# A change to a kernel

A Trainium2 kernel in raw Bass. Each change is traced through the code before it is run; then its result is given, and at the end why.

## The inputs

From the reference program:

~~~python
D_MODEL = 1024
BATCH = 1
SEQ = 128
DEPTH = 1
DEC_BATCH = 1
DEC_SEQ = 1024
PAST_LEN = 128
GRID_W = 64
D_RWKV = 512
HEAD_SIZE = 64
N_HEADS_RWKV = D_RWKV // HEAD_SIZE
D_DECAY_LORA = 64
D_ICLR_LORA = 64
D_GATE_LORA = 128
N_DIR = 2
GN_EPS = 64e-5
D_POOL = D_MODEL - D_RWKV
POOL_WINDOWS = (2, 4, 8, 16)
N_POOL_GROUPS = len(POOL_WINDOWS)
POOL_GROUP = D_POOL // N_POOL_GROUPS
N_EXPERTS = 16
CAPACITY_FACTOR = 2
D_EXPERT = 2 * D_MODEL
N_MOD = 6
RMS_EPS = 1e-6
OFF_K = D_RWKV
OFF_V = 2 * D_RWKV
OFF_G = 3 * D_RWKV
OFF_W = OFF_G + D_GATE_LORA
OFF_A = OFF_W + N_DIR * D_DECAY_LORA
OFF_POOL = OFF_A + N_DIR * D_ICLR_LORA
D_IN = OFF_POOL + D_POOL
kernel_name = 'hybrid_rwkv7_pool_ecmoe_diffusion_step'
_drawn_inputs = setup_inputs
def setup_inputs(seed: int = 0) -> dict:
    key = jax.random.key(seed)
    ks = jax.random.split(key, 32)
    f32 = jnp.float32
    L = DEPTH
    D = D_MODEL
    def nrm(k, shape, s):
        return jax.random.normal(k, shape, f32) * s
    return {
        'x_prompt': nrm(ks[0], (BATCH, SEQ, D), 1.0),
        'x_sample': nrm(ks[1], (DEC_BATCH, DEC_SEQ, D), 1.0),
        'state_rwkv': nrm(ks[2], (DEC_BATCH, L, N_DIR, N_HEADS_RWKV, HEAD_SIZE, HEAD_SIZE), 0.3),
        'c': nrm(ks[3], (DEC_BATCH, D), 1.0),
        'c_ctx': nrm(ks[4], (D,), 1.0),
        'norm1': 1.0 + nrm(ks[5], (L, D), 0.05),
        'norm2': 1.0 + nrm(ks[6], (L, D), 0.05),
        'norm_f': 1.0 + nrm(ks[7], (D,), 0.05),
        'ada_w': nrm(ks[8], (L, D, N_MOD * D), 0.5 * D ** -0.5),
        'ada_b': nrm(ks[9], (L, N_MOD * D), 0.05),
        'w_in': nrm(ks[10], (L, D, D_IN), D ** -0.5),
        'mu_shift': 0.5 + nrm(ks[11], (L, OFF_POOL), 0.1),
        'w0': -1.0 + nrm(ks[12], (L, N_DIR, D_RWKV), 0.5),
        'w_up': nrm(ks[13], (L, N_DIR, D_DECAY_LORA, D_RWKV), 0.1 * D_DECAY_LORA ** -0.5),
        'a0': nrm(ks[14], (L, N_DIR, D_RWKV), 0.5),
        'a_up': nrm(ks[15], (L, N_DIR, D_ICLR_LORA, D_RWKV), 0.1 * D_ICLR_LORA ** -0.5),
        'g_up': nrm(ks[16], (L, D_GATE_LORA, D_RWKV), D_GATE_LORA ** -0.5),
        'k_k': 0.85 + nrm(ks[17], (L, D_RWKV), 0.05),
        'k_a': 1.0 + nrm(ks[18], (L, D_RWKV), 0.05),
        'r_k': nrm(ks[19], (L, D_RWKV), 0.1),
        'ln_x_w': 1.0 + nrm(ks[20], (L, D_RWKV), 0.05),
        'ln_x_b': nrm(ks[21], (L, D_RWKV), 0.02),
        'pool_w': nrm(ks[22], (L, N_POOL_GROUPS, POOL_GROUP, POOL_GROUP), POOL_GROUP ** -0.5),
        'pool_scale': 1.0 + nrm(ks[23], (L, D_POOL), 0.05),
        'w_out': nrm(ks[24], (L, D, D), D ** -0.5),
        'w_router': nrm(ks[25], (L, D, N_EXPERTS), D ** -0.5),
        'w1': nrm(ks[26], (L, N_EXPERTS, D, D_EXPERT), D ** -0.5),
        'w3': nrm(ks[27], (L, N_EXPERTS, D, D_EXPERT), D ** -0.5),
        'w2': nrm(ks[28], (L, N_EXPERTS, D_EXPERT, D), D_EXPERT ** -0.5),
    }
def setup_inputs(seed=0):
    import zlib
    import numpy as np
    out = dict(_drawn_inputs(seed))
    spreads = {}
    factors = {'state_rwkv': 8.0,
     'norm2': 5.346,
     'w_up': 3.528,
     'ln_x_w': 8.0,
     'ln_x_b': 8.0,
     'pool_scale': 5.295}
    for name, (base, spread) in spreads.items():
        noise = np.random.default_rng([zlib.crc32(name.encode()), seed]).standard_normal(out[name].shape)
        drawn = base * np.exp(spread * noise) if base else spread * noise
        out[name] = __import__('jax').numpy.asarray(drawn.astype(out[name].dtype))
    for name, factor in factors.items():
        out[name] = (out[name] * factor).astype(out[name].dtype)
    return out
~~~

## The kernel

This version passes the check below. Parts that the changes do not touch are left out, as marked.

~~~python
from contextlib import ExitStack
import numpy as np
import concourse.bass as bass
from concourse import mybir
ALU = mybir.AluOpType
ACT = mybir.ActivationFunctionType
AXX = mybir.AxisListType.X
F32 = mybir.dt.float32
U32 = mybir.dt.uint32
ds = bass.ds
P = 128
D = 1024
KT = D // P
SEQ, DEC = 128, 1024
NTOK = SEQ + DEC
# ... lines 16 to 20 left out
CT = DR // P
NPROJ = 19
NZ = 15
T_R, T_K, T_V, T_G, T_W, T_A, T_POOL = 0, 4, 8, 12, 13, 14, 15
CH = 64
NCH = NTOK // CH
LEVELS = 6
WINDOWS = (2, 4, 8, 16)
# ... lines 29 to 31 left out
CAP_P = 2 * SEQ // NE
# ... lines 33 to 36 left out
PIECE = NTOK // 3
PCOLS = {}
# ... lines 39 to 65 left out
class Signals:
    def __init__(self, sem, steps):
        self.sem, self.steps, self.at = sem, steps, 0
# ... lines 69 to 72 left out
class Chain:
    def __init__(self, eng, sem, base=0):
        self.eng, self.sem, self.base, self.n = eng, sem, base, 0
    def __call__(self, ins):
        ins.then_inc(self.sem, 1)
        self.n += 1
        self.eng.wait_ge(self.sem, self.base + self.n)
def project_phase(nc, st, io, keep):
# ... lines 81 to 111 left out
    banks = [st.enter_context(nc.psum_tensor(f"front_bank{i}", [P, 512], F32)) for i in range(8)]
# ... lines 113 to 163 left out
    def _(eng):
        def load_ada(j):
            for h in range(2):
                if not isinstance(j, int) or j > 0:
                    eng.wait_ge(ada_used, 2 * j - 1 + h)
                if h == 0 and (not isinstance(j, int) or j >= NEARLY):
                    eng.dma_start(ada_b[0:1], io["ada_b"][ds(j * 512, 512)].unsqueeze(0)).then_inc(ada_in[0], 16)
# ... lines 171 to 205 left out
    def _(eng):
        def count(g):
            eng.dma_start(cnt[:], io["inv_cnt"][g].unsqueeze(0).to_broadcast([P, NTOK])).then_inc(cnt_in, 16)
# ... lines 209 to 213 left out
        for g, w in enumerate(WINDOWS):
            hi = w - 1 - w // 2
# ... lines 216 to 246 left out
    def _(eng):
# ... lines 248 to 328 left out
    def _(eng):
# ... lines 330 to 337 left out
        for g in range(3):
            ts = slice(g * XG, (g + 1) * XG)
            eng.wait_ge(sq_done, g + 1)
            eng.tensor_scalar(ss[:, 1, ts], ss[:, 0, ts], 1.0 / D, RMS_EPS, ALU.mult, ALU.add).then_inc(rms_v, 1)
            eng.wait_ge(rms_s, g + 1)
            eng.reciprocal(ss[:, 3, ts], ss[:, 2, ts]).then_inc(rms_v, 1)
# ... lines 344 to 357 left out
        n0, n1 = PCOLS["norm1"]
# ... lines 359 to 362 left out
        for k in range(0, KT, 2):
            for s, (lo, hi) in enumerate(((0, SEQ), (SEQ, NTOK))):
                eng.tensor_scalar(hT[:, k, lo:hi], hT[:, k, lo:hi], g1[:, k, s:s + 1], mod[:, k, s:s + 1],
                                  ALU.mult, ALU.add).then_inc(h_done_v, 1)
        def shift(m, b, sh):
# ... lines 368 to 375 left out
            eng.wait_ge(shift_chain, sh.base + sh.n)
# ... lines 377 to 379 left out
            eng.wait_ge(shift_chain, sh.base + sh.n)
            for lo, hi, g in ((0, SEQ, 0), (SEQ, NTOK, 1)):
                zz = z[:, m, lo:hi] if isinstance(m, int) else z[:, ds(m, 1), lo:hi].rearrange("p a c -> p (a c)")
                eng.tensor_tensor(zz, zz, nsum[:, lo + g:hi + g], ALU.add).then_inc(shift_chain, 1)
            sh.n += 2
            eng.wait_ge(shift_chain, sh.base + sh.n)
# ... lines 386 to 414 left out
    def _(eng):
# ... lines 416 to 492 left out
def scan_phase(nc, st, io, keep):
# ... lines 494 to 496 left out
    NB = NTOK // P
# ... lines 498 to 504 left out
    gt = sb("gt", [P, 2, PIECE])
    reset = sb("reset", [P, PIECE])
# ... lines 507 to 511 left out
    ht = sb("ht", [P, 2, NCH + 3])
# ... lines 513 to 524 left out
    banks = [st.enter_context(nc.psum_tensor(f"bank{i}", [P, 512], F32)) for i in range(8)]
    INV, G, Y_BANK, Z_BANK = banks[0:2], banks[2:6], banks[6], banks[7]
# ... lines 527 to 535 left out
    spread_v = sem("spread_v")
    job_p = sem("job_pe")
    par_v = sem("par_v")
    span_v = sem("span_v")
# ... lines 540 to 561 left out
    am_v = sem("am_v")
# ... lines 563 to 575 left out
    NCELL = CT * NB
    NPAIR = NCELL // 2
# ... lines 578 to 583 left out
        lo = 6 if lv % 2 else 2 if lv == 0 else 0
# ... lines 585 to 587 left out
        lo = 6 if lv % 2 else 2 if lv == 0 else 0
# ... lines 589 to 591 left out
    def place(keys, u, i):
        return 2 * i + sum(keys[v] == keys[u] for v in range(u))
    def x_place(lv, u, i):
        return place(SIDE[lv], u, i)
    def t_place(lv, u, c, i):
        if lv == 0:
            return c, 4 * i + u
        return side(lv, u, c), place(SIDE[lv], u, i)
    def tt_place(lv, u, c, i):
        if lv == 0:
            return c, place(SIDE[1], u, i)
        return side(lv, u, c), place([turns(lv, v) for v in range(4)], u, i)
    def mixed(keys):
        zero, one = ([u for u in range(4) if keys[u] == k] for k in range(2))
# ... lines 606 to 612 stand in the diff
        kh = s[:, 4 * NTOK:6 * NTOK].rearrange("p (d c) -> p d c", d=2)
        nb = s[:, 6 * NTOK:8 * NTOK].rearrange("p (d c) -> p d c", d=2)
        return kr, kh, nb
    def piece(c):
        return slice(c * PIECE, (c + 1) * PIECE)
    def squares(t):
        return bufs(t)[0][:, 0, 1] if t < 2 else kdt[:, 0]
    def head(t, name):
        lo = PCOLS["head"][0] + t * 10 + HP[name]
# ... lines 622 to 625 left out
    def cols(n, d, c):
        lo = where(n, d)[1] * P + c * CH
        return slice(lo, lo + CH)
# ... lines 629 to 635 left out
    def exists(n):
        return 0 <= n < NCELL
# ... lines 638 to 655 left out
    def jobs(p, k):
        found = []
        if p == -1:
            for lo, num, name, t in ((0, 1, "ks", 0), (1, 3, "w", 0), (4, 3, "a", 0), (7, 3, "kb", 0), (10, 3, "w", 1)):
                if lo <= k < lo + num:
                    found.append((name, t, k - lo))
        if p == 0 and 1 <= k < 4:
            found.append(("bonus", 0, k - 1))
        for t, base in PREP.items():
            r = p - base
            spots = {"ks": ((0, 0),), "w": ((0, 1), (0, 2), (0, 3)) if t > 1 else (), "a": ((1, 0), (1, 1), (1, 2)),
                     "kb": ((1, 3), (2, 0), (2, 1)), "bonus": ((3, 1), (3, 2), (3, 3))}
            for name, at in spots.items():
                if (r, k) in at:
                    found.append((name, t, at.index((r, k))))
        for t, base in NORM.items():
            r = p - base
            spots = {"mean": ((0, 2), (0, 3), (1, 0)), "var": ((1, 1), (1, 2), (2, 4)),
                     "gate": ((3, 4), (3, 4), (4, 4)) if t < 2 else ((3, 2), (3, 3), (3, 4))}
            for name, at in spots.items():
                for c in range(3):
                    if at[c] == (r, k):
                        found.append((name, t, c))
        if p == TAIL:
            found.append((("mean", "var", "gate")[k // 3], 3, k % 3))
        return found
    def spots_of(p):
        return {-1: 13, TAIL: 9}.get(p, SLOTS_JOB)
    taken = {}
    after = {}
    at_s = at_v = 0
    for p in range(-1, TAIL + 1):
        for k in range(spots_of(p)):
            after[(p, k)] = (at_s, at_v)
            for name, t, c in jobs(p, k):
# ... lines 691 to 693 left out
                elif name == "var":
                    at_s += 1
                    taken[(name, t, c)] = at_s
                elif name == "kb":
# ... lines 698 to 703 left out
    for p in range(-1, TAIL + 1):
        for k in range(spots_of(p)):
            for job in jobs(p, k):
                order_pe[job] = len(order_pe) + 1
    assert len(order_pe) == 7 * CT * 3 + CT
    def job_banks(p, k, job):
        if p == -1:
            return G[0:2] if k % 2 == 0 else G[2:4]
# ... lines 712 to 719 stand in the diff
        return job_banks(p, k, (name, t, c))
    block = st.enter_context(nc.Block())
    @block.sync
    def _(eng):
        eng.dma_start(reset[:], io["reset"][0:PIECE].unsqueeze(0).to_broadcast([P, PIECE])).then_inc(scan_in, 16)
        def load_up(t):
            if t > 0:
                eng.wait_ge(job_s, taken[("a", t - 1, 2)])
            for w, src in ((up_w, "w_up"), (up_a, "a_up")):
                eng.dma_start(w[:], io[src][:, t * P:(t + 1) * P]).then_inc(up_in, 16)
        def load_g(t):
            if t > 0:
                eng.wait_ge(job_v, taken[("gate", t - 1, 2)])
# ... lines 733 to 755 left out
        eng.wait_ge(job_v, taken[("bonus", 2, 2)])
# ... lines 757 to 765 left out
    def _(eng):
        def level(n, lv):
            p = n // 2
            if lv == 0:
                eng.wait_ge(am_v, n + 1)
            if lv >= 2:
                eng.wait_ge(x_pe, p * LEVELS + lv - 1)
            elif p > 0:
                eng.wait_ge(x_pe, (p - 1) * LEVELS + lv + 5)
            eng.tensor_tensor(scores(n % 2, lv), cell[:, n % 4, :, 2:8:4].rearrange("p h d c -> p d h c"),
                              lvl[:, :, lv].unsqueeze(2).to_broadcast([P, 2, 2, CH]), ALU.mult).then_inc(lm_p, 1)
        def begin_tt(n):
            eng.wait_ge(lm_p, 2 * (n // 2) * (LEVELS + 1) + 2 * (n % 2) + 1)
            s = lm[:, n % 2, 2:6]
            eng.tensor_tensor(s, s, eye.unsqueeze(1).to_broadcast([P, 4, CH]), ALU.add).then_inc(lm_p, 1)
        def kd(t, c):
            eng.wait_ge(rate_s, 3 * t + c + 1)
            eng.tensor_tensor(kdt[:, :, piece(c)], kdt[:, :, piece(c)],
                              z[:, T_K + t, piece(c)].unsqueeze(1).to_broadcast([P, 2, PIECE]), ALU.mult).then_inc(kd_p, 1)
        def kr(t, c):
            eng.wait_ge(exp_s, 3 * t + c + 1)
            buf = bufs(t)[0]
            for k, src in ((0, T_K), (1, T_R)):
                eng.tensor_tensor(buf[:, :, k, piece(c)], buf[:, :, k, piece(c)],
                                  z[:, src + t, piece(c)].unsqueeze(1).to_broadcast([P, 2, PIECE]), ALU.mult).then_inc(kr_p, 1)
        def bonus(t, c):
            eng.wait_ge(khnb_v, 3 * t + c + 1)
            x = kdt[:, 0, piece(c)]
            eng.tensor_tensor(x, x, kdt[:, 1, piece(c)], ALU.add).then_inc(bs_p, 1)
            eng.wait_ge(bs_p, 6 * t + 2 * c + 1)
# ... lines 796 to 802 stand in the diff
            eng.wait_ge(yn_p, 9 * t + 3 * c + 2)
            eng.tensor_tensor(y, y, z[:, T_R + t, piece(c)], ALU.add).then_inc(yn_p, 1)
        def between(p, q):
            for t, base in PREP.items():
                r = p - base
                if (r, q) in ((1, 4), (1, 5), (2, 0)):
                    kd(t, ((1, 4), (1, 5), (2, 0)).index((r, q)))
                if (r, q) in ((2, 4), (3, 0), (3, 2)):
                    kr(t, ((2, 4), (3, 0), (3, 2)).index((r, q)))
                if (r, q) in ((3, 2), (3, 4), (3, 5)):
# ... lines 813 to 819 stand in the diff
            level(n, 0)
            begin_tt(n)
        for n in range(2):
            level(n, 1)
        for c in range(3):
            bonus(0, c)
        for p in range(NPAIR):
            a = 2 * p
            between(p, 0)
            for q in range(1, 5):
# ... lines 830 to 832 left out
                between(p, q)
# ... lines 834 to 837 left out
            between(p, 5)
# ... lines 839 to 844 left out
    def _(eng):
        def sigma(t, c):
            kr, kh, _ = bufs(t)
            eng.wait_ge(job_p, order_pe[("w", t, c)])
            b = bank_of("w", t, c)
            eng.activation(kr[:, 0, 0, piece(c)], b[0][:, 0:PIECE], ACT.Sigmoid, bias=head(t, "w0f")).then_inc(job_s, 1)
            eng.activation(kh[:, 1, piece(c)], b[1][:, 0:PIECE], ACT.Sigmoid, bias=head(t, "w0b")).then_inc(job_s, 1)
        def rate(t, c):
            nb = bufs(t)[2]
            eng.wait_ge(job_p, order_pe[("a", t, c)])
            b = bank_of("a", t, c)
            for d, name in enumerate(("a0f", "a0b")):
                eng.activation(nb[:, d, piece(c)], b[d][:, 0:PIECE], ACT.Sigmoid, bias=head(t, name)).then_inc(job_s, 1)
            if t > 0:
                eng.wait_ge(job_v, taken[("bonus", t - 1, c)])
# ... lines 860 to 862 left out
        def square(t, c):
            if t > 1:
                eng.wait_ge(job_v, taken[("bonus", t - 1, 2)])
            eng.activation(squares(t)[:, piece(c)], z[:, T_K + t, piece(c)], ACT.Square,
                           scale=head(t, "k_k")).then_inc(square_s, 1)
        def root(name, t, c):
# ... lines 869 to 873 left out
            else:
                eng.activation(gt[:, (3 * t + c) % 2], b[0][:, 0:PIECE], ACT.Sqrt, bias=head(t, "eps")).then_inc(job_s, 1)
        def exps(t, c, half):
            kr, kh, _ = bufs(t)
            if half == 0:
                eng.wait_ge(span_v, 21 * t + 7 * c + 7)
# ... lines 880 to 883 left out
            else:
                eng.activation(kr[:, 1, 0, piece(c)], kr[:, 1, 0, piece(c)], ACT.Exp, scale=DECAY_C)
                eng.activation(kh[:, 0, piece(c)], kh[:, 0, piece(c)], ACT.Exp, scale=DECAY_C)
                eng.activation(kh[:, 1, piece(c)], kh[:, 1, piece(c)], ACT.Exp, scale=-DECAY_C).then_inc(exp_s, 1)
        def centres(t):
            eng.wait_ge(span_v, 21 * t + 17)
            if t > 1:
                eng.wait_ge(st_v, states_before(NB * (t - 1), 0))
            eng.activation(ec[:, t % 2], ht[:], ACT.Exp, scale=-DECAY_C).then_inc(ec_s, 1)
        def deviation(t, c):
# ... lines 894 to 897 left out
            eng.activation(gt[:, j % 2], z[:, T_K + t, piece(c)], ACT.Square, scale=HS ** -0.5).then_inc(sq_s, 1)
# ... lines 899 to 925 left out
        def take_tok(n):
            eng.wait_ge(tok_pe, n + 1)
            for g in range(2):
                ins = eng.activation(toks[:, n % 4, :, 4 * g:4 * g + 4].rearrange("p h s c -> p s h c"),
                                     G[g][:].rearrange("p (s h c) -> p s h c", s=4, h=2), ACT.Copy)
            ins.then_inc(tok_s, 1)
        def take_d(n):
            eng.wait_ge(d_pe, n + 1)
            eng.activation(toks[:, n % 4, :, 8:10].rearrange("p h s c -> p h (s c)"),
                           G[n % 2][:, 0:256].rearrange("p (h x) -> p h x", h=2), ACT.Copy).then_inc(d_s, 1)
        def take_y(n):
# ... lines 937 to 940 left out
            for d in range(2) if i else (0,):
                b = where(n, d)[1]
                ins = eng.activation(z[:, T_K + t, b * P:(b + 1) * P], Y_BANK[:, d * P:(d + 1) * P], ACT.Copy)
            ins.then_inc(y_s, 1)
        def spot(p, k):
            for name, t, c in jobs(p, k):
# ... lines 947 to 952 left out
        def between(p, q):
            for t, base in PREP.items():
                r = p - base
                if r == 0 and q <= 3:
                    square(t, q - 1)
                spots = ((2, 2), (2, 3), (2, 4), (2, 5), (3, 1), (3, 2))
                if (r, q) in spots:
                    j = spots.index((r, q))
                    if j == 0:
                        centres(t)
# ... lines 963 to 969 stand in the diff
            square(0, c)
        eng.wait_ge(par_v, 2)
        for k in range(10):
            spot(-1, k)
        for c in range(3):
# ... lines 975 to 979 left out
        for p in range(NPAIR):
# ... lines 981 to 985 left out
            for lv in range(1, LEVELS):
# ... lines 987 to 1000 left out
                between(p, lv)
# ... lines 1002 to 1010 left out
        for n in (NCELL - 2, NCELL - 1):
            take_wu(n)
        for n in (NCELL - 2, NCELL - 1):
# ... lines 1014 to 1021 left out
    @block.vector
    def _(eng):
        for c in range(2):
            eng.memset(INV[c][H[1 - c], 4 * CH:8 * CH], 0.0)
        eng.memset(ht[:], 0.0).then_inc(par_v, 1)
        eng.wait_ge(scan_in, 16)
# ... lines 1028 to 1068 stand in the diff
            k3 = kx.rearrange("p (b c x) -> p b c x", c=2, x=CH)
# ... lines 1070 to 1090 stand in the diff
            eng.wait_ge(ec_s, t + 1)
            if t > 1:
                eng.wait_ge(n_s, NB * (t - 1))
            for d in range(2):
                ins = eng.tensor_tensor(fc[:, s, d], ec[:, s, d, 0:NCH + 2], ec[:, s, d, 1:NCH + 3], ALU.mult)
            ins.then_inc(fc_v, 1)
        def masked(n):
            eng.wait_ge(ab_pe, n + 1)
            for h in range(2):
                ins = eng.tensor_tensor(cell[:, n % 4, h, 0:8].rearrange("p (d m k) c -> p d m (k c)", d=2, m=2),
                                        G[2 + h][:].rearrange("p (d m x) -> p d m x", d=2, m=2), mask, ALU.mult)
            ins.then_inc(am_v, 1)
        def take_x(p, lv):
            eng.wait_ge(x_pe, p * LEVELS + lv + 1)
            for r in range(2):
                ins = eng.tensor_tensor(xw[:, r], INV[r][:, 0:4 * CH].rearrange("p (j c) -> p j c", j=4),
                                        eye.unsqueeze(1).to_broadcast([P, 4, CH]), ALU.add)
            ins.then_inc(x_v, 1)
        def take_t(p, lv):
# ... lines 1110 to 1115 left out
            else:
                if p > 0:
                    eng.wait_ge(wu_pe, 2 * p)
                ins = eng.tensor_copy(tf[:, 1].rearrange("p j c -> p (j c)"), INV[1][:, 4 * CH:8 * CH])
            ins.then_inc(t_v, 1)
        def take_f(n):
            t, kr = n // NB, bufs(n // NB)[0]
# ... lines 1123 to 1129 left out
        def move_state(n, k):
# ... lines 1131 to 1144 left out
            for d in range(2):
# ... lines 1146 to 1148 left out
                ins = eng.scalar_tensor_tensor(out, Z_BANK[:, d * HS:(d + 1) * HS], fc[:, s, d, j:j + 1],
                                               mrn[:, n % 2, d, c, 2], ALU.mult, ALU.add)
            ins.then_inc(st_v, 1)
        def add_y(n):
# ... lines 1153 to 1159 left out
            for d in range(2) if i else (1,):
                b = where(n, d)[1]
                yb = z[:, T_K + t, b * P:(b + 1) * P]
                ins = eng.tensor_tensor(yb, yb, Y_BANK[:, d * P:(d + 1) * P], ALU.add)
            ins.then_inc(y_v, 1)
        def take_job(name, t, c):
# ... lines 1166 to 1172 left out
            yb = z[:, T_K + t, piece(c)]
            if name == "bonus":
                eng.wait_ge(kr_p, 6 * t + 2 * c + 2)
                ins = eng.tensor_tensor(z[:, T_R + t, piece(c)], b, z[:, T_V + t, piece(c)], ALU.mult)
            if name == "mean":
                ins = eng.scalar_tensor_tensor(yb, b, -1.0 / HS, yb, ALU.mult, ALU.add)
            if name == "gate":
                eng.wait_ge(yn_p, 9 * t + 3 * c + 3)
                ins = eng.tensor_tensor(z[:, T_R + t, piece(c)], yb, b, ALU.mult)
            ins.then_inc(job_v, 1)
# ... lines 1183 to 1206 stand in the diff
                              z[:, T_K + t, piece(c)].unsqueeze(1).to_broadcast([P, 2, PIECE]), ALU.mult).then_inc(kd_p, 1)
        def kr(t, c):
            eng.wait_ge(exp_s, 3 * t + c + 1)
            buf = bufs(t)[0]
            for k, src in ((0, T_K), (1, T_R)):
                eng.tensor_tensor(buf[:, :, k, piece(c)], buf[:, :, k, piece(c)],
# ... lines 1213 to 1226 stand in the diff
        for p in range(NPAIR):
            a = 2 * p
            old = (a - 2, a - 1) if p > 0 else ()
            new = (a + 2, a + 3) if p + 1 < NPAIR else ()
            take_t(p, 0)
            for lv in range(1, LEVELS):
                take_x(p, lv)
                if old:
                    if lv == 1:
                        take_f(old[0])
                    if lv == 2:
                        take_f(old[1])
                    if lv == 3:
# ... lines 1240 to 1245 stand in the diff
                if lv == 3:
                    if old:
                        add_y(old[0])
                    if new:
                        masked(new[0])
                if lv == 4:
# ... lines 1252 to 1254 left out
                    if new:
                        masked(new[1])
                    spot(p, 1)
                if lv == 5:
                    spot(p, 2)
                    if old:
# ... lines 1261 to 1267 stand in the diff
            move_state(n, 1)
            add_y(n)
# ... lines 1270 to 1276 stand in the diff
    def _(eng):
        def mm(out, a, b, start=True, stop=True):
            return eng.matmul(out, a, b, start=start, stop=stop, skip_group_check=True)
        def ready(t):
            eng.wait_ge(kr_p, 6 * t + 6)
            eng.wait_ge(khnb_v, 3 * t + 3)
        def ab(n):
            t = n // NB
            kr, kh, nb = bufs(t)
            ready(t)
            if n > 0:
                eng.wait_ge(am_v, n)
            if n % 2 == 0 and n >= 4:
                eng.wait_ge(n_s, n - 2)
            for d in range(2):
                for k, src in enumerate((kh, nb)):
                    for c in range(2):
                        for h in range(2):
                            cs = cols(n, d, c)
                            ins = mm(G[2 + h][H[c], d * 256 + k * P:d * 256 + (k + 1) * P], src[H[h], d, cs], kr[H[h], d, :, cs])
            ins.then_inc(ab_pe, 1)
        def tok(n):
            t = n // NB
            kr, kh, nb = bufs(t)
# ... lines 1301 to 1303 left out
            for s, (d, src) in enumerate(((0, "v"), (0, "kh"), (0, "nb"), (1, "v"), (1, "kh"), (1, "nb"), (0, "kk"), (1, "kk"))):
                lo = where(n, d)[1] * P
                cs = slice(lo, lo + P)
                a = {"v": z[:, T_V + t, cs], "kh": kh[:, d, cs], "nb": nb[:, d, cs], "kk": kr[:, d, 0, cs]}[src]
                ins = eng.transpose(G[s // 4][:, s % 4 * P:(s % 4 + 1) * P], a, ident)
            ins.then_inc(tok_pe, 1)
        def dv(n):
            eng.wait_ge(tok_s, 2 * (n // 2) + 2)
            eng.wait_ge(am_v, n + 1)
# ... lines 1313 to 1371 left out
        def fin(n):
# ... lines 1373 to 1375 left out
            else:
                eng.wait_ge(am_v, min(n + 4, NCELL))
            for d in range(2):
                for part in range(3):
                    for c in range(2):
                        for h in range(2):
                            k = toks[H[c], n % 4, h]
                            v, kh, nbt, w, uu = k[:, 3 * d], k[:, 3 * d + 1], k[:, 3 * d + 2], k[:, 6 + d], k[:, 8 + d]
# ... lines 1384 to 1423 left out
        def job(p, k, name, t, c):
            b = job_banks(p, k, (name, t, c))
            ps = piece(c)
            if name in ("w", "a"):
                w, src = {"w": (up_w, T_W), "a": (up_a, T_A)}[name]
# ... lines 1429 to 1437 left out
            elif name == "kb":
                eng.wait_ge(par_v, 2 * t + 4)
                for j in range(NB // 3):
                    for m in range(2):
                        for h in range(2):
                            i = c * (NB // 3) + j
                            ins = mm(b[m][H[h], j * CH:(j + 1) * CH], rt[H[m], h, i:i + 1].to_broadcast([HS, HS]), eye[H[m]])
            elif name == "gate":
                eng.wait_ge(upg_in, 16 * (t + 1))
                ins = mm(b[0][:, 0:PIECE], up_g[:], z[:, T_G, ps])
            else:
                if name == "bonus":
# ... lines 1450 to 1454 left out
                for h in range(2):
                    a = head(t, "r_k")[H[h]].to_broadcast([HS, HS]) if name == "bonus" else blk[H[h], H[h]]
                    x = {"bonus": kdt[H[h], 0, ps],
                         "mean": z[H[h], T_K + t, ps], "var": gt[H[h], (3 * t + c) % 2]}[name]
                    ins = mm(b[0][H[h], 0:PIECE], a, x)
            ins.then_inc(job_p, 1)
        def evicted(p, k):
            s, v = after[(p, k)]
            if s:
                eng.wait_ge(job_s, s)
            if v:
                eng.wait_ge(job_v, v)
        def spot(p, k):
            if not jobs(p, k):
                return
            if p == -1:
                if k >= 2:
# ... lines 1472 to 1483 stand in the diff
            spot(-1, k)
        evicted(0, 0)
        for n in range(2):
            ab(n)
        for p in range(NPAIR):
# ... lines 1489 to 1492 left out
            evicted(p, 0)
# ... lines 1494 to 1546 left out
        eng.wait_ge(n_s, NCELL)
        for k in range(9):
            spot(TAIL, k)
def output_phase(nc, st, io, keep):
# ... lines 1551 to 1554 left out
    x1 = keep["wide"][:].rearrange("p (t c) -> p t c", t=NT)
# ... lines 1556 to 1565 left out
    h2 = sb("h2_sb", [P, D])
# ... lines 1567 to 1606 left out
    def _(eng):
        def bcast(dst, section, got):
            for s in range(2):
                src = io["modrow"][s, (section - 2) * D:(section - 1) * D].unsqueeze(0).to_broadcast([P, D])
                eng.dma_start(dst[:, s], src).then_inc(got, 16)
# ... lines 1612 to 1615 left out
        eng.dma_start(x1[:, 0:1], x_v[:, 0:1]).then_inc(res_in, 16)
        bcast(gn2, 4, norm_in)
        eng.dma_start(nrm2[:], io["norm2"].unsqueeze(0).to_broadcast([P, D])).then_inc(norm_in, 16)
        bcast(sh2, 3, norm_in)
        eng.dma_start(wr[:], io["w_router"].rearrange("(k p) n -> p k n", p=P)).then_inc(norm_in, 16)
        eng.dma_start(x1[:, 1:NT], x_v[:, 1:NT]).then_inc(latent_in, 16)
        def store(t):
            eng.wait_ge(norm_chain, t * V_NORM + V_X1)
            acc = io["acc"][t * P:(t + 1) * P] if isinstance(t, int) else io["acc"][ds(t * P, P)]
            eng.dma_start(acc, tile_of(x1, t)).then_inc(x1_out, 16)
            eng.wait_ge(norm_chain, t * V_NORM + V_H2)
            dst = io["h2"][t * P:(t + 1) * P] if isinstance(t, int) else io["h2"][ds(t * P, P)]
            eng.dma_start(dst, h2[:]).then_inc(h2_out, 16)
# ... lines 1629 to 1637 left out
    def _(eng):
        eng.memset(prT[:], 0.0).then_inc(prT_done, 1)
    @block.tensor
    def _(eng):
# ... lines 1642 to 1688 left out
    def _(eng):
# ... lines 1690 to 1694 left out
        def squares(t):
            eng.wait_ge(norm_chain, t * V_NORM + V_X1)
            eng.activation(tmp[:], tile_of(x1, t), ACT.Square, accum_out=st8[:, 0:1]).then_inc(x1_sq, 1)
# ... lines 1698 to 1741 left out
    def _(eng):
# ... lines 1743 to 1797 left out
def expert_phase(nc, st, io, keep):
# ... lines 1799 to 1805 left out
    tie, slot, tokid, slot_p, piece = (ecst[:, ECOLS[n][0]:ECOLS[n][1]] for n in ("tie", "slot", "tokid", "slot_p", "piece"))
# ... lines 1807 to 1815 left out
    before = sb("before", [P, D])
    after = sb("after", [P, DEC])
# ... lines 1818 to 1885 left out
    def _(eng):
        sl = lambda v, e: v[ds(e, 1)].rearrange("o p k f -> (o p) k f")
        def load_up(e, c, which=(0, 1)):
# ... lines 1889 to 1892 left out
            for n in which:
                dst, src = ((w1c, w1v), (w3c, w3v))[n]
                eng.dma_start(dst[:, b], sl(src[new:], e)[:, :, c0 * FC:(c0 + 1) * FC]).then_inc(w13_in[b], 16)
# ... lines 1896 to 1911 left out
        for s in range(2):
            eng.dma_start(gt2[:, s], io["modrow"][s, 3 * D:4 * D].unsqueeze(0).to_broadcast([P, D])).then_inc(last_in, 16)
        for k in range(KT):
            eng.dma_start(gt2p[k * CAP_P:(k + 1) * CAP_P], io["modrow"][0, 3 * D + k * P:3 * D + (k + 1) * P].unsqueeze(0).to_broadcast([CAP_P, P])).then_inc(last_in, 16)
        eng.dma_start(nf[:], io["norm_f"].unsqueeze(0).to_broadcast([P, D])).then_inc(last_in, 16)
# ... lines 1917 to 1924 left out
    def _(eng):
        def row(e):
            src = io["probsT"][e:e + 1] if isinstance(e, int) else io["probsT"][ds(e, 1)]
            eng.dma_start(prow[:], src.to_broadcast([P, NTOK])).then_inc(prow_in, 16)
# ... lines 1929 to 1934 left out
        def take_y(e):
            eng.wait_ge(down_done, (e + 1) * NCHUNK)
            for j in range(3):
                k0, k1 = 3 * j, min(3 * j + 3, KT)
# ... lines 1939 to 1987 left out
    def _(eng):
        eng.sem_inc(acc_free, 1)
        def gather(e):
# ... lines 1991 to 1994 left out
            eng.indirect_dma_start(xs[:], None, io["h2"], bass.IndirectOffsetOnAxis(ap=idx_s[:, 0], axis=0)).then_inc(gathered, 16)
            eng.indirect_dma_start(xp[:], None, h2_pieces, bass.IndirectOffsetOnAxis(ap=idx_p[:, 0], axis=0)).then_inc(gathered, 16)
        def scatter(e):
            eng.wait_ge(y_scaled, 2 * e + 2)
            eng.sem_inc(began, 1)
            eng.indirect_dma_start(io["acc"], bass.IndirectOffsetOnAxis(ap=idx_s[:, 1], axis=0), ys[:], None,
                                   compute_op=ALU.add).then_inc(scattered, 16)
            eng.indirect_dma_start(acc_pieces, bass.IndirectOffsetOnAxis(ap=idx_p[:, 1], axis=0), yp[:], None,
                                   compute_op=ALU.add).then_inc(scattered, 16)
# ... lines 2004 to 2022 left out
    def _(eng):
# ... lines 2024 to 2030 left out
        def route_rank(e, t):
# ... lines 2032 to 2035 left out
            lo, hi = (0, SEQ) if t == 0 else (SEQ, NTOK)
# ... lines 2037 to 2044 left out
        def route_end(e):
            eng.wait_ge(rank_done, e * NT + NT)
            eng.tensor_reduce(rank[:], cnts[:], AXX, ALU.add).then_inc(route_v, 1)
# ... lines 2048 to 2051 left out
        def ids(e):
# ... lines 2053 to 2057 left out
            eng.tensor_scalar(idx_p[:, 0], ps_i[:, 258:259], float(KT), piece, ALU.mult, ALU.add).then_inc(ids_done, 1)
# ... lines 2059 to 2103 left out
        def inverse(ts, n):
            rows = slice(0, CAP_P) if n == 2 else slice(0, P)
            eng.wait_ge(fin_sq, NT + n)
            eng.tensor_scalar(s4[rows, ts, 1:2], s4[rows, ts, 0:1], 1.0 / D, RMS_EPS, ALU.mult, ALU.add).then_inc(fin_ms, 1)
            eng.wait_ge(fin_root, n + 1)
            eng.reciprocal(s4[rows, ts, 3:4], s4[rows, ts, 2:3]).then_inc(fin_inv, 1)
# ... lines 2110 to 2123 left out
        eng.tensor_tensor(ys[:], ys[:], xs[:], ALU.add).then_inc(fin_row, 1)
        late, sums = late_p[0:CAP_P, 0:D], before[0:CAP_P]
# ... lines 2126 to 2131 left out
        eng.tensor_tensor(late, late, sums, ALU.add).then_inc(fin_row, 1)
# ... lines 2133 to 2137 left out
    def _(eng):
# ... lines 2139 to 2216 left out
        lo = CCOLS["lvl"][0]
# ... lines 2218 to 2235 left out
def constants():
# ... lines 2237 to 2249 left out
        for lv in range(LEVELS):
# ... lines 2251 to 2264 left out
    reset = (np.arange(NTOK) % CH != 0).astype(np.float32)
    inv = np.zeros((len(WINDOWS), NTOK), np.float32)
# ... lines 2267 to 2273 left out
def kernel(**inputs):
# ... lines 2275 to 2286 left out
        lo = PCOLS["head"][0] + HP[name]
        par[:, lo:lo + 40:10] = cols(v)
    par[:, PCOLS["head"][0] + HP["eps"]:PCOLS["head"][1]:10] = GN_EPS
    consts, econsts, reset, inv = constants()
# ... lines 2291 to 2309 left out
~~~

## The check

Each version is built for the chip and then run in the instruction-level simulator with its race detector on. The run must end, and the outputs must be finite and agree with the reference within bounds. A version can fail by a data race, a semaphore race, a deadlock, NaN or inf, wrong values, a read of memory that it has not written, or a refusal by the build. The simulator fills memory that was never written with NaN and refuses most reads of bytes that still belong to an earlier tile. The race detector takes semaphore waits and drains, with what follows from them, as order. Queue order serves between TensorE's matmuls and transposes, except in the row-tile case below; on another engine it does not order a compute instruction's write after an earlier compute instruction's read, whatever the distance. It also counts as data races, when nothing orders them, two engines on one PSUM bank and 32-partition quadrant, reads included; two matmuls from different row tiles of one tiling mode into one bank and quadrant; and two Pool instructions in which different Q7 cores both read or both write the same 16 partitions, the cores being counted from each operand's start partition. A wait on an engine's compute instruction covers its earlier compute instructions. Most reads of SBUF or PSUM bytes last written under another tensor's name are refused, padding included.

## Change 1, to the kernel above

~~~diff
--- before.py
+++ after.py
@@ -606,7 +606,7 @@
         return [(i, u) for i in range(2) for pair in zip(zero, one) for u in pair]
     SLOTS_JOB = 5
     PREP = {1: 0, 2: 4, 3: 8}
-    NORM = {0: 6, 1: 10, 2: 14}
+    NORM = {0: 10, 1: 12, 2: 14}
     def bufs(t):
         s = keep["wide"] if t % 2 == 0 else set1
         kr = s[:, 0:4 * NTOK].rearrange("p (d k c) -> p d k c", d=2, k=2)
@@ -712,8 +712,9 @@
         if p == TAIL:
             return [G[k % 4]]
         if k == 4:
-            return [G[2 + jobs(p, k).index(job)]]
-        return [G[1]] if job[0] in ("bonus", "gate") else G[0:2]
+            return [G[jobs(p, k).index(job)]]
+        two = G[2:4] if k == 3 else G[0:2]
+        return two[1:2] if job[0] in ("bonus", "gate") else two
     spot_of = {job: (p, k) for p in range(-1, TAIL + 1) for k in range(spots_of(p)) for job in jobs(p, k)}
     def bank_of(name, t, c):
         p, k = spot_of[(name, t, c)]
@@ -796,7 +797,7 @@
             eng.tensor_tensor(x, x, z[:, T_R + t, piece(c)], ALU.mult).then_inc(bs_p, 1)
         def normed(t, c):
             y = z[:, T_K + t, piece(c)]
-            eng.wait_ge(spread_v, 3 * t + c + 1)
+            eng.wait_ge(spread_v, 9 * t + 3 * c + 3)
             eng.tensor_tensor(y, y, gt[:, (3 * t + c) % 2], ALU.mult).then_inc(yn_p, 1)
             eng.wait_ge(yn_p, 9 * t + 3 * c + 1)
             eng.tensor_scalar(y, y, head(t, "ln_w"), head(t, "ln_b"), ALU.mult, ALU.add).then_inc(yn_p, 1)
@@ -813,7 +814,7 @@
                     bonus(t, ((3, 2), (3, 4), (3, 5)).index((r, q)))
             for t, base in NORM.items():
                 r = p - base
-                spots = ((2, 1), (2, 3), (3, 2))
+                spots = ((2, 2), (2, 4), (3, 3))
                 if (r, q) in spots:
                     normed(t, spots.index((r, q)))
         for n in range(2):
@@ -963,7 +964,7 @@
                     exps(t, j // 2, j % 2)
             for t, base in NORM.items():
                 r = p - base
-                spots = ((0, 5), (1, 1), (2, 3))
+                spots = ((0, 5), (1, 4), (2, 3))
                 if (r, q) in spots:
                     deviation(t, spots.index((r, q)))
         for c in range(3):
@@ -1028,41 +1029,43 @@
         eng.wait_ge(par_v, 1)
         k_a = par[:, PCOLS["head"][0] + HP["k_a"]:PCOLS["head"][1]:10]
         eng.tensor_scalar(ka1[:], k_a, -1.0, 1.0, ALU.mult, ALU.add).then_inc(par_v, 1)
-        def scans(t, c):
+        def scan(t, c, d):
             kr, kh, _ = bufs(t)
             eng.wait_ge(job_s, taken[("w", t, c)])
-            eng.tensor_tensor_scan(kh[:, 0, piece(c)], reset[:], kr[:, 0, 0, piece(c)], 0.0, ALU.mult, ALU.add).then_inc(span_v, 1)
-            eng.tensor_tensor_scan(kr[:, 1, 0, piece(c)], reset[:], kh[:, 1, piece(c)], 0.0, ALU.mult, ALU.add).then_inc(span_v, 1)
-        def centre(t, c):
+            src, dst = ((kr[:, 0, 0], kh[:, 0]), (kh[:, 1], kr[:, 1, 0]))[d]
+            eng.tensor_tensor_scan(dst[:, piece(c)], reset[:], src[:, piece(c)], 0.0, ALU.mult, ALU.add).then_inc(span_v, 1)
+        def sums_of(t, c):
             kr, kh, _ = bufs(t)
+            return kh[:, 0, piece(c)], kr[:, 1, 0, piece(c)]
+        def parts_of(c):
             NC = PIECE // CH
-            parts = ((0, 2, 1), (2, NC, 2)) if c == 0 else ((0, NC, c * NC + 2),)
+            return ((0, 2, 1), (2, NC, 2)) if c == 0 else ((0, NC, c * NC + 2),)
+        def halves(t, c):
             eng.wait_ge(span_v, 21 * t + 7 * c + 2)
             if t > 0:
                 eng.wait_ge(ec_s, t)
-            sums = (kh[:, 0, piece(c)], kr[:, 1, 0, piece(c)])
             for d in range(2):
-                for lo, hi, at in parts:
-                    ins = eng.tensor_scalar(ht[:, d, at + lo:at + hi], sums[d].rearrange("p (n c) -> p n c", c=CH)[:, lo:hi, CH - 1],
+                for lo, hi, at in parts_of(c):
+                    ins = eng.tensor_scalar(ht[:, d, at + lo:at + hi], sums_of(t, c)[d].rearrange("p (n c) -> p n c", c=CH)[:, lo:hi, CH - 1],
                                             0.5, None, ALU.mult)
             ins.then_inc(span_v, 1)
+        def centre(t, c, d):
             eng.wait_ge(span_v, 21 * t + 7 * c + 3)
-            for d in range(2):
-                for lo, hi, at in parts:
-                    s3 = sums[d].rearrange("p (n c) -> p n c", c=CH)[:, lo:hi]
-                    ins = eng.tensor_tensor(s3, s3, ht[:, d, at + lo:at + hi].unsqueeze(2).to_broadcast([P, hi - lo, CH]), ALU.subtract)
-                ins.then_inc(span_v, 1)
-            own = (kr[:, 0, 0, piece(c)], kh[:, 1, piece(c)])
-            for d in range(2):
-                eng.wait_ge(span_v, 21 * t + 7 * c + 4 + d)
-                eng.tensor_tensor(own[d], sums[d], own[d], ALU.subtract).then_inc(span_v, 1)
+            for lo, hi, at in parts_of(c):
+                s3 = sums_of(t, c)[d].rearrange("p (n c) -> p n c", c=CH)[:, lo:hi]
+                ins = eng.tensor_tensor(s3, s3, ht[:, d, at + lo:at + hi].unsqueeze(2).to_broadcast([P, hi - lo, CH]), ALU.subtract)
+            ins.then_inc(span_v, 1)
+        def own(t, c, d):
+            kr, kh, _ = bufs(t)
+            x = (kr[:, 0, 0, piece(c)], kh[:, 1, piece(c)])[d]
+            eng.wait_ge(span_v, 21 * t + 7 * c + 4 + d)
+            eng.tensor_tensor(x, sums_of(t, c)[d], x, ALU.subtract).then_inc(span_v, 1)
         def invert(t):
             eng.wait_ge(job_s, taken[("ks", t, 0)])
             eng.tensor_scalar(rt[:], rt[:], 1e-12, None, ALU.max).then_inc(par_v, 1)
             eng.wait_ge(par_v, 2 * t + 3)
             eng.reciprocal(rt[:], rt[:]).then_inc(par_v, 1)
         def unit(t, c):
-            nb = bufs(t)[2]
             kx = z[:, T_K + t, piece(c)]
             eng.wait_ge(kd_p, 3 * t + c + 1)
             eng.wait_ge(job_p, order_pe[("kb", t, c)])
@@ -1070,21 +1073,24 @@
             for m, b in enumerate(bank_of("kb", t, c)):
                 eng.scalar_tensor_tensor(k3[:, :, m], k3[:, :, m], head(t, "k_k"), b[:, 0:PIECE // 2].rearrange("p (b x) -> p b x", x=CH),
                                          ALU.mult, ALU.mult).then_inc(job_v, 1)
+        def weigh(t, c):
+            nb = bufs(t)[2]
+            kx = z[:, T_K + t, piece(c)]
             eng.wait_ge(job_v, taken[("kb", t, c)])
             eng.wait_ge(rate_s, 3 * t + c + 1)
             eng.scalar_tensor_tensor(nb[:, :, piece(c)], nb[:, :, piece(c)], -1.0, kx.unsqueeze(1).to_broadcast([P, 2, PIECE]),
                                      ALU.mult, ALU.mult).then_inc(unit_v, 1)
-        def spread(t, c):
-            x = gt[:, (3 * t + c) % 2]
+        def spread(t, c, j):
+            x = gt[:, (3 * t + c) % 2, j * P:(j + 1) * P]
             eng.wait_ge(job_s, taken[("var", t, c)])
-            for j in range(3):
-                ins = eng.reciprocal(x[:, j * P:(j + 1) * P], x[:, j * P:(j + 1) * P])
-            ins.then_inc(spread_v, 1)
-        def keys(t, c):
+            eng.reciprocal(x, x).then_inc(spread_v, 1)
+        def key_nb(t, c):
             _, kh, nb = bufs(t)
             eng.wait_ge(exp_s, 3 * t + c + 1)
             eng.wait_ge(unit_v, 3 * t + c + 1)
             eng.tensor_tensor(nb[:, :, piece(c)], nb[:, :, piece(c)], kh[:, :, piece(c)], ALU.mult)
+        def key_kh(t, c):
+            _, kh, _ = bufs(t)
             eng.tensor_tensor(kh[:, :, piece(c)], kh[:, :, piece(c)], kdt[:, :, piece(c)], ALU.mult).then_inc(khnb_v, 1)
         def factors(t):
             s = t % 2
@@ -1183,24 +1189,32 @@
         def spot(p, k):
             for name, t, c in jobs(p, k):
                 take_job(name, t, c)
-        def between(p, q):
+        FIRST = {(0, "t1"): ("s00",), (0, "t2"): ("s01",), (0, "x3"): ("h0", "c00"), (0, "x4"): ("c01", "o00", "o01"),
+                 (0, "x5"): ("s10",), (0, "t5"): ("inv", "s11"), (1, "t1"): ("h1", "c10", "c11"), (1, "t2"): ("o10",), (1, "x3"): ("o11", "s20"),
+                 (1, "x4"): ("s21",), (1, "x5"): ("h2", "c20"), (2, "t1"): ("c21", "o20"), (2, "t2"): ("o21",), (2, "x3"): ("u0",),
+                 (2, "x4"): ("n0",), (2, "x5"): ("u1",), (2, "t5"): ("u2",), (3, "t1"): ("k0",), (3, "t2"): ("n1",), (3, "x3"): ("k1",),
+                 (3, "t3"): ("f", "n2"), (3, "x4"): ("k2",)}
+        LATER = {(0, "t5"): ("inv", "s00"), (1, "t1"): ("s01",), (1, "t2"): ("h0", "c00"), (1, "x3"): ("c01", "o00"), (1, "x4"): ("o01", "s10"),
+                 (1, "x5"): ("s11",), (1, "t5"): ("h1", "c10"), (2, "t1"): ("c11", "o10"), (2, "t2"): ("o11",), (2, "x3"): ("s20",),
+                 (2, "x4"): ("s21", "u0"), (2, "x5"): ("h2", "c20", "c21"), (2, "t5"): ("o20", "o21"), (3, "x1"): ("u1",), (3, "t1"): ("n0", "k0"),
+                 (3, "t2"): ("n1",), (3, "x3"): ("k1",), (3, "t3"): ("f", "u2"), (3, "x4"): ("n2", "k2")}
+        SPREAD = {(1, "x5"): (0, 0), (1, "t5"): (0, 1), (2, "x1"): (0, 2), (2, "t1"): (1, 0), (2, "t2"): (1, 1), (2, "x3"): (1, 2),
+                  (3, "x1"): (2, 0), (3, "t1"): (2, 1), (3, "t2"): (2, 2)}
+        def prepare(t, what):
+            if what == "inv":
+                invert(t)
+            elif what == "f":
+                factors(t)
+            else:
+                f = {"s": scan, "h": halves, "c": centre, "o": own, "u": weigh, "n": key_nb, "k": key_kh}[what[0]]
+                f(t, *(int(x) for x in what[1:]))
+        def between(p, place):
             for t, base in PREP.items():
-                r = p - base
-                if r == 1 and q in (1, 3, 5):
-                    scans(t, q // 2)
-                if (r, q) in ((1, 2), (1, 4), (2, 1)):
-                    centre(t, ((1, 2), (1, 4), (2, 1)).index((r, q)))
-                if (r, q) == (0, 5):
-                    invert(t)
-                if r == 3 and q in (1, 2, 3):
-                    keys(t, q - 1)
-                if (r, q) == (3, 3):
-                    factors(t)
+                for what in (FIRST if t == 1 else LATER).get((p - base, place), ()):
+                    prepare(t, what)
             for t, base in NORM.items():
-                r = p - base
-                spots = ((1, 5), (2, 2), (3, 1))
-                if (r, q) in spots:
-                    spread(t, spots.index((r, q)))
+                if (p - base, place) in SPREAD:
+                    spread(t, *SPREAD[(p - base, place)])
         def kd(t, c):
             eng.wait_ge(rate_s, 3 * t + c + 1)
             eng.tensor_tensor(kdt[:, :, piece(c)], kdt[:, :, piece(c)],
@@ -1213,14 +1227,16 @@
                                   z[:, src + t, piece(c)].unsqueeze(1).to_broadcast([P, 2, PIECE]), ALU.mult).then_inc(kr_p, 1)
         invert(0)
         for c in range(3):
-            scans(0, c)
-            centre(0, c)
+            for what in (f"s{c}0", f"s{c}1", f"h{c}", f"c{c}0", f"c{c}1", f"o{c}0", f"o{c}1"):
+                prepare(0, what)
             kd(0, c)
             spot(-1, 7 + c)
+            weigh(0, c)
         for c in range(3):
             eng.wait_ge(job_v, taken[("kb", 0, c)])
             kr(0, c)
-            keys(0, c)
+            key_nb(0, c)
+            key_kh(0, c)
         factors(0)
         for n in range(2):
             masked(n)
@@ -1240,6 +1256,7 @@
                         move_state(old[0], 1)
                     if lv == 5:
                         move_state(old[1], 1)
+                between(p, f"x{lv}")
                 take_t(p, lv)
                 if lv == 2 and old:
                     move_state(old[0], 0)
@@ -1261,7 +1278,7 @@
                         add_y(old[1])
                     spot(p, 3)
                     spot(p, 4)
-                between(p, lv)
+                between(p, f"t{lv}")
         for n in (NCELL - 2, NCELL - 1):
             take_f(n)
             move_state(n, 0)
@@ -1270,7 +1287,8 @@
         for k in range(3):
             spot(TAIL, k)
         for c in range(3):
-            spread(3, c)
+            for j in range(3):
+                spread(3, c, j)
         for k in range(6, 9):
             spot(TAIL, k)
     @block.tensor
@@ -1472,12 +1490,14 @@
                     evicted(p, k - 1)
             elif p == TAIL:
                 evicted(p, max(0, k - 3))
-            elif k < 4:
+            elif k < 3:
                 evicted(p, k)
                 if k == 0:
                     eng.wait_ge(d_s, 2 * p + 2)
+            elif k == 3:
+                eng.wait_ge(am_v, min(2 * p + 4, NCELL))
             else:
-                eng.wait_ge(am_v, min(2 * p + 4, NCELL))
+                evicted(p, 3)
             for name, t, c in jobs(p, k):
                 job(p, k, name, t, c)
         for k in range(13):
~~~

### Trace

1. The diff, in order.
- NORM bases go from 6/10/14 to 10/12/14.
- job_banks: k == 4 uses G[0], G[1]; k == 3 uses G[2:4].
- Pool normed: waits spread_v 9t+3c+3; spots are (2,2), (2,4), (3,3).
- ScalarE deviation(t,1) moves to (1,4).
- VectorE scans and centre are split into scan, halves, centre and own on span_v. weigh leaves unit, keys is split in two, and spread becomes three pieces.
- VectorE between is driven by the tables FIRST (t = 1), LATER (t = 2, 3) and SPREAD, at places x{lv} and t{lv}.
- Prologue and tail call the pieces.
- TensorE spot: k < 3 waits evicted and k == 0 adds d_s; k == 3 waits am_v; k == 4 waits evicted(p, 3).

2. Banks. Can two jobs meet on one bank? With NORM 0 at 10 and PREP 3 at 8, p = 11, k = 1 holds bonus(3,0) and var(0,0). Bonus gets G[1], and var writes b[0] = G[0]. At p = 13, k = 4 the two gates get indices 0 and 1. At p = 14, k = 4 gate(0,2) gets G[0] and var(1,2) gets G[1]. No spot holds three jobs. At p = 17 the gates sit at k = 2, 3, 4 on G[1], G[3], G[0]. Distinct.

3. Reuse of banks. k = 4 now follows jobs of k ≤ 2 on G[0:2]. `evicted(p, 3)` waits for after[(p, 3)], which is recorded before the k = 3 jobs and counts everything through k = 2. k = 3 uses G[2:4], whose last readers, where there is a new pair, are the masked calls of the new pair: `eng.wait_ge(am_v, min(2 * p + 4, NCELL))`. The next pair starts with evicted(p, 0), which counts every earlier job. That closes.

4. gt buffers. Index j = 3t+c, buffer j % 2. deviation(0,2) at p = 12, q = 3 reuses buffer 0 after normed(0,0) at p = 12, q = 2. deviation(1,0) at p = 12, q = 5 reuses buffer 1 after normed(0,1) at q = 4. deviation(1,1) at p = 13, q = 4 follows normed(0,2) at q = 3. deviation(2,0) at p = 14, q = 5 follows normed(1,1) at q = 4. The sequence is feasible; deviation's own waits are left out.

5. spread_v. Each (t, c) gives three increments, c in order, t in order. First trip: spread(0,0,·) falls at p = 11 x5, p = 11 t5 and p = 12 x1, value 3; normed(0,0) waits 3. Middle: normed(1,1) waits 15 = 9+3+3. Last: t = 3, c = 2 waits 36, and the tail produces it. The counts agree.

6. span_v counts per (t, c): scan d0 1, scan d1 2, halves 3, centre 4 and 5, own 6 and 7. Halves waits 7c+2, centre 7c+3, own 7c+4+d. FIRST and LATER both keep s, s, h, c, c, o, o within each c and never start c+1 before c ends. So the sums are right, and each read of a VectorE result stands behind a semaphore wait, as the Trainium skill (VectorE page, on DRAIN) demands.

7. Keys. weigh precedes key_nb for every c in both tables. FIRST: u0 x3, n0 x4, u1 x5, u2 t5, k0, n1, k1, n2, k2. khnb_v is raised by key_kh only, later on the same engine than key_nb, so it covers both. LATER: n2 and k2 at (3, x4), after u2 at (3, t3). Sound.

8. Early scans against old readers. LATER s01 for t = 2 runs at p = 5, t1 and writes kr[:, 1, 0] of the wide buffer. take_f(8) runs at p = 5, lv 1 and its read is left out. sigma(2, 2) already overwrites kr[:, 0, 0] at p = 4 in the passing version. Whether take_f touches the k = 0 half for d = 1 is not printed, so nothing is found here.

9. Now the ScalarE consumers of span_v. At spots (2,2), (2,3), (2,4), (2,5), (3,1), (3,2) ScalarE runs exps, and at j == 0, spot (2,2), first centres(t): `eng.wait_ge(span_v, 21 * t + 17)`. 17 = 14 + 3, so halves(t, 2) must have completed. Where does VectorE issue it?
- Before: scans(t,2) at (1,5) and centre(t,2) at (2,1), ahead of spot (2,2).
- FIRST, t = 1: h2 at (1, "x5"), value 21+17 = 38 in the pair before. Fine.
- LATER: `(2, "x5"): ("h2", "c20", "c21")`. This is later than lv 2 in the same pair.

10. Numbers for t = 2, base 4, pair p = 6. Increments from t = 0, 1: 42. For c = 0: s00 (4,t5), s01 and h0, c00 in pair 5 and so on, 7 in all: 49. For c = 1: c11 and o10 at (6,t1), o11 at (6,t2): 56. s20 at (6,x3): 57. s21 at (6,x4): 58. h2 at (6,x5): 59. centres(2) waits 42+17 = 59. ScalarE therefore stands in between(6, 2) at 58 until VectorE has passed take_x(6, 5) and reached x5.

11. Can VectorE reach x5 with ScalarE stopped at lv 2? take_x(6,5) needs x_pe >= 42, so TensorE must finish the inversion levels of pair 6. On the way VectorE also passes add_y(10) at lv 3, masked(14), masked(15) and spot(6,1). That spot is kb(2,2), whose TensorE job sits behind spot(6,0) with `eng.wait_ge(d_s, 2 * p + 2)` = 14. take_d(13) on ScalarE raises that, after tok_s for the pair and the dv products. ScalarE's calls at each lv (lines 987 to 1000) are left out. The loop `for lv in range(1, LEVELS)` on ScalarE calls between in each trip, so with the wait standing at lv 2 whatever it holds for lv 3, 4, 5 cannot run. The printed take_t branch copies only tf[:, 1], which suggests that ScalarE takes the other half in some levels; this is not printed.

12. A second leg: Pool at (2,4) runs kr(2,0), which waits exp_s 7, from exps(2,0,1) at ScalarE spot (2,3), behind the stalled centres. Pool's level calls for q = 4 are probably issued before between, so this leg alone need not close the cycle. The ScalarE queue is strict FIFO (the Trainium skill, PSUM page), so no later copy slips past the wait.

13. Other ScalarE waits. exps(2,1,0) at (2,4) wants 56, reached at (6,t2). exps(2,2,0) at (3,1) wants 63, reached at (6,t5). Both fit LATER; only centres was left at a place that fitted the old order. The same happens for t = 3 at pair 10.

14. Weighing. Banks, gt reuse, spread_v and the key order hold. The one misfit is centres(2): ScalarE at pair 6, lv 2 needs halves(2,2), which VectorE issues after take_x(6,5), and progress to there needs d_s, and likely copies, from ScalarE's lv 3 to 5. The deciding ScalarE lines are hidden, so escape remains if all its needed work sits at lv ≤ 2. The forecast is a circular wait among ScalarE, VectorE and TensorE in pair 6.

Verdict before the run: it deadlocks (chance of passing: 12 in 100).

### Result

The version deadlocked.

~~~text
DeadlockException: Deadlock detected!
simulate(): machine quiescent with 10 timeline(s) still parked — deadlock:
  Core 0: ACT waits for DVE, DVE waits for PE, PE waits for ACT.
  The program has branches, so an instruction said to be still to come may never run.
  Core 0: ACT is stuck at I-2516 (EventSemaphore, just before kernel.py:893): span_v (Sem153) is 57 and must be >= 59. DVE I-3857 (TensorScalarPtr, kernel.py:1036) would add 1, but comes 2 instructions after I-3854, where DVE is stuck; 26 more instructions would add to it.
  Core 0: DVE is stuck at I-3854 (TensorTensor, kernel.py:1112): x_pe (Sem169) is 40 and must be >= 41. PE I-8577 (Matmult, kernel.py:1297) would add 1, but comes 16 instructions after I-8561, where PE is stuck; 67 more instructions would add to it.
  Core 0: PE is stuck at I-8561 (EventSemaphore, just before kernel.py:1297): t_s (Sem184) is 39 and must be >= 40. ACT I-2524 (Activation, kernel.py:911) would add 1, but comes 7 instructions after I-2516, where ACT is stuck; 68 more instructions would add to it.
  Core 0: PL is stuck at I-1651 (TensorTensor, kernel.py:790): exp_s (Sem158) is 6 and must be >= 7. ACT I-2534 (Activation, kernel.py:888) would add 1, but comes 14 instru
~~~

## Trying a fix

Steps 9 to 11 found this: ACT in `centres(2)` needs `span_v` 59 and sees 57; DVE waits for `x_pe` 41, PE for ACT's `t_s` 40. The cut PL line is step 12's `exp_s` 7. `centres` belongs at j == 4, where `exps(2, 2, 0)` already waits for 63.

~~~diff
--- before.py
+++ after.py
@@ -960,5 +960,5 @@
                 if (r, q) in spots:
                     j = spots.index((r, q))
-                    if j == 0:
+                    if j == 4:
                         centres(t)
                     exps(t, j // 2, j % 2)
~~~

At spot (3,1) `centres` waits for 21t+17, just before `exps(t, 2, 0)` waits for 21t+21, so its `span_v` wait adds nothing. `factors(t)` at (3, "t3") still follows, and the next tile's `halves`, the other reader of `ec_s`, comes later. The same mend serves t = 3. The deadlock may have hidden a fault from pair 10 on: `deviation(t, 1)` at (1,4) against `var` at (1,2), whose TensorE place is left out. Chance of passing: 66 in 100.

The patched version passed the check.

The run confirms that centres(t) at j == 4 ends the circular wait, and no later fault showed, though the version was not run on a chip. The patch cures the fault and keeps the tables. It gives up the earlier place at (2,2), also for t = 1, where h2 came in time. Moving "h2" forward in LATER might be another mend, which was not run; "s20", "s21" and the steps that the `span_v` count puts before them would have to stay ahead of it. "the other reader of `ec_s`" holds for printed lines only.

## Why change 1 failed

No engine passes its own unmet wait, so an awaited increment must not depend on work that the waiting engine does later. The message and the code give this rule. Before the change, centre(t, 2), which held the halves step, was issued at (2,1), ahead of centres at (2,2). The Trainium skill (debugging hangs page) names an unsatisfiable set of semaphore waits as a cause of hangs, so a chip would hang too; not run.

The trace in hindsight. The forecast was right, and steps 9 and 10 decided it.

Step 10 is false in "stands in between(6, 2) at 58": s21, the 58th increment, comes after take_x(6, 4), where VectorE stopped, so the value was 57.

Step 11 looked to take_x(6,5) and x_pe 42, and offered d_s 14 at spot(6,0) as a leg. The message shows 41 and t_s; that d_s comes from ScalarE's lv 3 to 5, as step 14 has it, is shown by no printed line. The step's guess at ScalarE copies rested on left-out lines, and the message bears it out.

The result settles step 14's doubt that all needed ScalarE work might sit at lv 2 or earlier. Step 13's finding that only centres was misplaced agrees with the patched version's pass. Step 8's open read is settled by no printed line; that pass shows only that the simulator raised nothing there.

To carry over. When producer steps are re-spaced over a software pipeline, list each cross-engine wait on their counter, including those in code the change leaves alone, and check that the awaited increment is issued before any point that needs later work from the waiting engine.
